# A change to a kernel

A Trainium2 kernel in raw Bass. Each change is traced through the code before it is run; then its result is given, and at the end why.

## The inputs

From the reference program:

~~~python
D_MODEL = 1024
BATCH = 1
SEQ = 256
DEPTH = 1
N_META = 16
EPS = 1e-6
MLA_HEADS = 8
Q_LORA = 384
KV_LORA = 256
QK_NOPE = 64
QK_ROPE = 32
V_DIM = 64
ROPE_BASE = 10000.0
Q_BLOCK = 128
LRU_WIDTH = D_MODEL
LRU_BLOCKS = 8
LRU_BW = LRU_WIDTH // LRU_BLOCKS
CONV_WIDTH = 4
LRU_C = 8.0
N_EXPERTS = 32
TOP_K = 4
D_FF = D_MODEL
SWIGLU_ALPHA = 1.702
SWIGLU_LIMIT = 7.0
EXPERT_BLOCK = 128
OFF_CQ = 0
OFF_CKV = OFF_CQ + Q_LORA
OFF_KR = OFF_CKV + KV_LORA
OFF_RX = OFF_KR + QK_ROPE
OFF_RG = OFF_RX + LRU_WIDTH
OFF_GATE = OFF_RG + LRU_WIDTH
D_IN = OFF_GATE + 2 * D_MODEL
kernel_name = 'hybrid_mla_rglru_moe_meta'
_drawn_inputs = setup_inputs
def setup_inputs(seed: int = 0) -> dict:
    key = jax.random.key(seed)
    ks = jax.random.split(key, 32)
    f32 = jnp.float32
    def nrm(k, shape, scale):
        return jax.random.normal(k, shape, f32) * scale
    def gain(k, shape):
        return 1.0 + 0.01 * jax.random.normal(k, shape, f32)
    L = DEPTH
    a0 = jax.random.uniform(ks[13], (L, LRU_WIDTH), f32, 0.9, 0.999)
    return {
        'x': nrm(ks[0], (BATCH, SEQ, D_MODEL), 1.0),
        'meta_tokens': nrm(ks[1], (N_META, D_MODEL), 1.0),
        'norm_mix_g': gain(ks[2], (L, D_MODEL)),
        'w_in': nrm(ks[3], (L, D_MODEL, D_IN), D_MODEL ** -0.5),
        'b_gate': nrm(ks[4], (L, 2 * D_MODEL), 0.02),
        'q_norm_g': gain(ks[5], (L, Q_LORA)),
        'w_uq': nrm(ks[6], (L, Q_LORA, MLA_HEADS * (QK_NOPE + QK_ROPE)), Q_LORA ** -0.5),
        'kv_norm_g': gain(ks[7], (L, KV_LORA)),
        'w_ukv': nrm(ks[8], (L, KV_LORA, MLA_HEADS * (QK_NOPE + V_DIM)), KV_LORA ** -0.5),
        'w_ao': nrm(ks[9], (L, MLA_HEADS * V_DIM, D_MODEL), (MLA_HEADS * V_DIM) ** -0.5),
        'conv_w': nrm(ks[10], (L, CONV_WIDTH, LRU_WIDTH), CONV_WIDTH ** -0.5),
        'conv_b': nrm(ks[11], (L, LRU_WIDTH), 0.02),
        'w_rg_a': nrm(ks[12], (L, LRU_BLOCKS, LRU_BW, LRU_BW), LRU_BW ** -0.5),
        'b_rg_a': nrm(ks[14], (L, LRU_WIDTH), 0.02),
        'w_rg_x': nrm(ks[15], (L, LRU_BLOCKS, LRU_BW, LRU_BW), LRU_BW ** -0.5),
        'b_rg_x': nrm(ks[16], (L, LRU_WIDTH), 0.02),
        'rg_lambda': jnp.log(a0) - jnp.log1p(-a0),
        'w_ro': nrm(ks[17], (L, LRU_WIDTH, D_MODEL), LRU_WIDTH ** -0.5),
        'w_out': nrm(ks[18], (L, D_MODEL, D_MODEL), D_MODEL ** -0.5),
        'norm_ffn_g': gain(ks[19], (L, D_MODEL)),
        'w_router': nrm(ks[20], (L, D_MODEL, N_EXPERTS), D_MODEL ** -0.5),
        'b_router': nrm(ks[21], (L, N_EXPERTS), 0.01),
        'w_up': nrm(ks[22], (L, N_EXPERTS, D_MODEL, 2 * D_FF), D_MODEL ** -0.5),
        'b_up': nrm(ks[23], (L, N_EXPERTS, 2 * D_FF), 0.02),
        'w_down': nrm(ks[24], (L, N_EXPERTS, D_FF, D_MODEL), D_FF ** -0.5),
        'b_down': nrm(ks[25], (L, N_EXPERTS, D_MODEL), 0.02),
        'norm_final_g': gain(ks[26], (D_MODEL,)),
    }
def setup_inputs(seed=0):
    import zlib
    import numpy as np
    out = dict(_drawn_inputs(seed))
    spreads = {}
    factors = {'b_gate': 3.245,
     'q_norm_g': 4.503,
     'kv_norm_g': 3.686,
     'b_rg_a': 33.802,
     'b_rg_x': 13.977,
     'b_up': 5.218,
     'b_down': 20.99,
     'norm_final_g': 176.431,
     'conv_b': 3.084,
     'norm_ffn_g': 3.097,
     'b_router': 4.33}
    for name, (base, spread) in spreads.items():
        noise = np.random.default_rng([zlib.crc32(name.encode()), seed]).standard_normal(out[name].shape)
        drawn = base * np.exp(spread * noise) if base else spread * noise
        out[name] = __import__('jax').numpy.asarray(drawn.astype(out[name].dtype))
    for name, factor in factors.items():
        out[name] = (out[name] * factor).astype(out[name].dtype)
    return out
~~~

## The kernel

This version passes the check below. Parts that the changes do not touch are left out, as marked.

~~~python
import math
from contextlib import ExitStack
import numpy as np
import concourse.bass as bass
from concourse import mybir
F32 = mybir.dt.float32
I32 = mybir.dt.int32
ALU = mybir.AluOpType
ACT = mybir.ActivationFunctionType
AX_X = mybir.AxisListType.X
P = 128
D = 1024
N_META = 16
SEQ = 256
T = SEQ + N_META
EPS = 1e-6
HEADS = 8
Q_LORA, KV_LORA = 384, 256
# ... lines 19 to 23 left out
E = 32
TOP_K = 4
# ... lines 26 to 30 left out
OFF_RX = OFF_KR + ROPE
OFF_RG = OFF_RX + D
OFF_GATE = OFF_RG + D
KT = D // P
QT = Q_LORA // P
KVT = KV_LORA // P
TT = SEQ // P
SCALE = (NOPE + ROPE) ** -0.5
GELU_C = math.sqrt(2.0 / math.pi)
MASKED = -3.0e38
SLOTS = 16
SLOT = 2048
CAP = 64
BLOCKS = SEQ // CAP
UNROLL = 4
PAIRED = (E - 12) // UNROLL
# ... lines 47 to 53 stand in the diff
            ("conv_b", 8), ("b_rg_a", 8), ("b_rg_x", 8), ("rg_lambda", 8), ("norm_ffn_g", 8)]
VEC_AT = {}
_n = 0
for _name, _rows in VEC_ROWS:
    VEC_AT[_name] = _n
    _n += _rows
NVEC = _n
CA = {}
_n = 0
for _name, _w in (("ones", 128), ("ident", 128), ("mask", 272), ("rot", 32), ("cos", T), ("sin", T), ("head", 2), ("fold", 32)):
    CA[_name] = (_n, _n + _w)
    _n += _w
NCA = _n
# ... lines 67 to 72 left out
def constants():
# ... lines 74 to 92 left out
    b[:, slice(*CB["slot_id"])] = np.arange(P) % CAP + 1
    n = np.arange(NCOL)
    b[:, slice(*CB["pick"])] = (n[None, :] % E == np.arange(P)[:, None] % E)
    b[:, slice(*CB["block_base"])] = CAP * (n // E)
    return a, b
def mixer_loads():
    loads = [("in", 0, 256), ("in", 256, 256), ("in", 512, 160), ("in", OFF_RX, 256), ("in", OFF_RG, 256),
             ("uq", 0, 384), ("uq", 384, 384), ("ukv", 0, 1024), ("gates", 0, 2)]
    for p in range(1, 4):
        loads += [("in", OFF_RX + 256 * p, 256), ("in", OFF_RG + 256 * p, 256), ("gates", 2 * p, 2)]
    loads += [("in", OFF_GATE + D + 256 * p, 256) for p in range(4)]
# ... lines 104 to 116 stand in the diff
        if kind == "gates":
            both = np.stack([g["w_rg_a"][0, a:a + w], g["w_rg_x"][0, a:a + w]], axis=0)
            flat = both.transpose(2, 0, 1, 3)
        else:
            m = g[{"in": "w_in", "ro": "w_ro", "uq": "w_uq", "ukv": "w_ukv", "ao": "w_ao", "out": "w_out"}[kind]][0]
            if kind == "uq":
                heads = m.reshape(Q_LORA, 2, HEADS // 2, QD)
# ... lines 124 to 130 stand in the diff
          norm_ffn_g, w_router, b_router, w_exp, b_up, b_down, norm_final_g, out):
    with ExitStack() as ctx:
        def sb(name, shape, dt=F32):
            return ctx.enter_context(nc.sbuf_tensor(name, shape, dt))
        def sem(name):
            return ctx.enter_context(nc.semaphore(name))
        ring = sb("ring", [P, SLOTS, SLOT])
        ca = sb("ca", [P, NCA])
        vec = sb("vec", [P, NVEC])
        small = sb("small", [P, 160])
        WORK = 22944
        SPARE = 32
        work = sb("work", [P, WORK])
        ps = ctx.enter_context(nc.psum_tensor("ps", [P, 8, 512], F32))
        at = [0]
        def view(n, start=None):
            a = at[0] if start is None else start
            if start is None:
                at[0] += n
            assert a + n <= WORK, (a, n)
            return work[:, a:a + n]
# ... lines 152 to 174 left out
        S = view(2 * 2 * T, gel_at + KT * SEQ + 256).rearrange("p (b h t) -> p b h t", b=2, h=2)
# ... lines 176 to 191 left out
        mT = view(KT * SEQ, rg_at).rearrange("p (k t) -> p k t", k=KT)
        UNIT = SPAN * SLOT
        LATE = SPARE + 4 * UNIT
# ... lines 195 to 197 left out
        X = view(TT * D, LATE + 2048).rearrange("p (i d) -> p i d", i=TT)
# ... lines 199 to 204 left out
        sel = view(2 * CAP, LATE + 4608).rearrange("p (b t) -> p b t", b=2)
# ... lines 206 to 209 left out
        actT2 = view(512, LATE + 4736).rearrange("p (j t) -> p j t", j=4)
        gpickT = view(TT * P, LATE + 5760).rearrange("p (i t) -> p i t", i=TT)
        wr = view(KT * E, LATE + 5760).rearrange("p (k e) -> p k e", k=KT)
        rank = view(TT * E, LATE + 5760).rearrange("p (i e) -> p i e", i=TT)
        pick = view(TT * P, LATE + 6016).rearrange("p (i u t) -> p i u t", i=TT, u=2)
        upper = view(P, LATE + 6016)
        logT = view(P, LATE + 6144)
        gpick = view(TT * P, LATE + 6272).rearrange("p (i t) -> p i t", i=TT)
        lgs = view(TT * (TOP_K + E), LATE + 6272).rearrange("p (i e) -> p i e", i=TT)
        lg = lgs[:, :, TOP_K:]
        brt = view(E, LATE + 6344)
# ... lines 221 to 226 stand in the diff
        topless = view(TT * (TOP_K + E), SPARE + 2 * UNIT + D).rearrange("p (i e) -> p i e", i=TT)
        late_ca = CA["mask"][0]
        posm = ca[:, late_ca:late_ca + TT * NCOL].rearrange("p (i n) -> p i n", i=TT)
        gate = ca[:, late_ca + 264:late_ca + 264 + TT * NCOL].rearrange("p (i n) -> p i n", i=TT)
        slot_id = ca[:, late_ca + 528:late_ca + 656]
        pick_e = ca[:, late_ca + 656:late_ca + 656 + NCOL]
        flag_i = sb("flag_i", [1, 1], I32)
        def ring_unit(j):
            s = (M0 + SPAN * j) % SLOTS
            return ring[:, s:s + SPAN, :].rearrange("p s n -> p (s n)")
# ... lines 237 to 248 left out
        ones = ca[:, slice(*CA["ones"])]
# ... lines 250 to 277 left out
        ss2 = col(2)
        ss2h = col(1)
        ssb = col(1)
        rs2 = col(2)
# ... lines 282 to 288 left out
        slot_loaded = [sem(f"slot_loaded{s}") for s in range(SLOTS)]
        unit_loaded = [sem(f"unit{r}_loaded") for r in range(2 * UNITS_E)]
        pair_loaded = [sem(f"pair{q}_loaded") for q in range(UNITS_E)]
        weights_used = sem("weights_used")
        const_in, vec_in_s, x_in_s = (
            sem(n) for n in ("const_in", "vec_in_s", "x_in_s"))
        xT_in_s = [sem(f"xT_in{c}") for c in range(4)]
        moe_in, bdn_in, gfin_in = (
            sem(n) for n in ("moe_in", "bdn_in", "gfin_in"))
        dve_chain = sem("dve_chain")
        softplus_in, sp_exp, hc_ready, consts_set = (
            sem(n) for n in ("softplus_in", "sp_exp", "hc_ready", "consts_set"))
        xsq_act, xsq_dve, xsum_done, xstd_done, xn_ready = (
            sem(n) for n in ("xsq_act", "xsq_dve", "xsum_done", "xstd_done", "xn_ready"))
        rstd_ready, rstd_done, sel0_ready, logits_read, xw_ready = (
            sem(n) for n in ("rstd_ready", "rstd_done", "sel0_ready", "logits_read", "xw_ready"))
        xs_read = sem("xs_read")
        proj_done, proj_read, lora_sq, lora_sum, lora_var = (
            sem(n) for n in ("proj_done", "proj_read", "lora_sq", "lora_sum", "lora_var"))
        lora_std, lora_ready, krot_done, qrot_done, rope_ready = (
            sem(n) for n in ("lora_std", "lora_ready", "krot_done", "qrot_done", "rope_ready"))
        scores_done, scores_read, rowmax_ready, exp_done, probs_ready = (
            sem(n) for n in ("scores_done", "scores_read", "rowmax_ready", "exp_done", "probs_ready"))
        probsT_done, probsT_ready, attn_done, attn_ready = (
            sem(n) for n in ("probsT_done", "probsT_ready", "attn_done", "attn_ready"))
        conv_ready, gelu_arg, gelu_tanh, gelu_free, lru_tanh = (
# ... lines 315 to 322 stand in the diff
            sem(n) for n in ("wr_ready", "hT_done", "hT_ready", "hT_ready2", "logits_done"))
        mask_ready, gexp_done, pos_done, logT_done, logT_ready, gate_ready = (
            sem(n) for n in ("mask_ready", "gexp_done", "pos_done", "logT_done", "logT_ready", "gate_ready"))
        gateT_done, flag_ready, pick_ready, route_ready = (
            sem(n) for n in ("gateT_done", "flag_ready", "pick_ready", "route_ready"))
        gather_done, xeT_ready, seeded, counts_read = (
            sem(n) for n in ("gather_done", "xeT_ready", "seeded", "counts_read"))
        gpickT_done, gpickT_ready, hidden_read, glu_ready, sig_done = (
            sem(n) for n in ("gpickT_done", "gpickT_ready", "hidden_read", "glu_ready", "sig_done"))
        lin_ready, act_ready, actT_done, actT_ready, y_ready = (
            sem(n) for n in ("lin_ready", "act_ready", "actT_done", "actT_ready", "y_ready"))
        turn2_done, turn2_ready, y2_ready, last_scat = (
            sem(n) for n in ("turn2_done", "turn2_ready", "y2_ready", "last_scat"))
        f_sumsq, f_std, f_rs, gained, fin_dve, fin_act, out_stored = (
            sem(n) for n in ("f_sumsq", "f_std", "f_rs", "gained", "fin_dve", "fin_act", "out_stored"))
        more_done = sem("more_done")
# ... lines 339 to 349 left out
        UNITS = [(g, b) for g in range(HEADS // 2) for b in range(TT)]
        NU = len(UNITS)
# ... lines 352 to 358 left out
        def _(spe):
            for c in (0, 2):
                spe.dma_start(xT[:, 2 * c:2 * c + 2, :], xT_in[:, 2 * c:2 * c + 2, :]).then_inc(xT_in_s[c], 16)
            spe.dma_start(vec[:, :], vec_in[:, :]).then_inc(vec_in_s, 16)
            for n, (kind, a, w) in enumerate(LOADS):
                s = n % SLOTS
                if n >= SLOTS:
                    spe.wait_ge(weights_used, n - SLOTS + 1)
                used = load_width(kind, w)
                spe.dma_start(ring[:, s, 0:used], w_mix[n, :, 0:used]).then_inc(slot_loaded[s], 16)
                if n == 5:
                    for k in range(TT):
                        spe.dma_start(X[:, k, :], x_in[0, P * k:P * k + P, :]).then_inc(x_in_s, 16)
            def fetch(n, c):
                r = UNITS_E * (n % 2) + c
                spe.dma_start(RING[r], w_exp[n, c // 2, :, UNIT * (c % 2):UNIT * (c % 2) + UNIT]).then_inc(unit_loaded[r], 16)
            def fetch_half(n, c, h):
                r = UNITS_E * (n % 2) + c
                a = UNIT * (c % 2) + SLOT * h
                spe.dma_start(RING[r][:, SLOT * h:SLOT * h + SLOT], w_exp[n, c // 2, :, a:a + SLOT]).then_inc(unit_loaded[r], 16)
            for c in range(6):
                if c == 5:
                    spe.wait_ge(proj_done, len(jobs))
# ... lines 382 to 393 stand in the diff
            fetch_half(1, 4, 1)
            spe.wait_ge(xn2_ready, TT + 1)
            fetch_half(1, 4, 0)
            for n in range(2, 8):
                for c in range(UNITS_E):
                    r = UNITS_E * (n % 2) + c
                    used = M0 + PER_EXPERT * (n - 2) + SPAN * c
                    if n < 4 and r in HALVED:
                        for h in range(SPAN):
                            spe.wait_ge(weights_used, used + h + 1)
                            fetch_half(n, c, h)
                    else:
                        spe.wait_ge(weights_used, used + SPAN)
# ... lines 407 to 410 left out
            with spe.Fori(0, PAIRED) as it:
                for u in range(UNROLL):
                    for p in range(3):
                        spe.wait_ge(weights_used, it * (UNROLL * PER_EXPERT) + (M0 + PER_EXPERT * (u + 6) + 4 * (p + 1)))
                        fetch_pair(it, u, p)
            for n, c in [(E - 4, c) for c in range(UNITS_E)] + [(E - 3, c) for c in range(UNITS_E)] \
                    + [(E - 2, c) for c in range(4)] + [(E - 1, c) for c in range(4)]:
                spe.wait_ge(weights_used, M0 + PER_EXPERT * (n - 2) + SPAN * (c + 1))
# ... lines 419 to 422 left out
            for t in range(4):
                spe.wait_ge(weights_used, M0 + PER_EXPERT * (E - 4) + KT + t + 1)
                fetch_part(4 + t // 2, E - 2, t, 0, SLOT).then_inc(slot_loaded[12 + t], 16)
            for t in range(4):
                spe.wait_ge(weights_used, M0 + PER_EXPERT * (E - 3) + KT + t + 1)
                if t < 3:
                    fetch_part(10 + t // 2, E - 1, t, 0, SLOT).then_inc(slot_loaded[8 + t], 16)
                else:
                    fetch_part(11, E - 1, t, 0, SLOT // 2).then_inc(slot_loaded[11], 16)
                    fetch_part(11, E - 1, t, SLOT // 2, SLOT).then_inc(slot_loaded[7], 16)
            spe.wait_ge(flag_ready, 1)
            over = spe.value_load(flag_i[0:1, 0:1], min_val=0, max_val=1)
            with spe.If(over > 0):
                with spe.Fori(0, BLOCKS - 1) as j:
                    with spe.Fori(0, E) as e:
                        spe.wait_ge(weights_used, j * (E * PER_EXPERT) + e * PER_EXPERT + (M0 + E * PER_EXPERT))
                        for c in range(UNITS_E):
                            spe.dma_start(RING[c], w_exp[e, c // 2, :, UNIT * (c % 2):UNIT * (c % 2) + UNIT])\
                               .then_inc(slot_loaded[c], 16)
                spe.wait_ge(more_done, (BLOCKS - 1) * E + 1)
            spe.wait_ge(gather_done, E)
            spe.dma_start(gfin, norm_final_g.rearrange("(a d) -> a d", a=1).broadcast_to([P, D])).then_inc(gfin_in, 16)
            for i, c, ready, count in ((0, 0, fin_dve, 1), (0, 1, fin_dve, 2), (1, 0, fin_dve, 3)):
                spe.wait_ge(ready, count)
                spe.dma_start(out[0, P * i:P * i + P, 512 * c:512 * c + 512], fin[:, i, 512 * c:512 * c + 512])\
                   .then_inc(out_stored, 16)
            spe.wait_ge(out_stored, 16 * 2 * TT)
        @block.tensor
        def _(pe):
            owed = [0]
            def settle(ins):
                if owed[0]:
                    ins.then_inc(weights_used, owed[0])
                    owed[0] = 0
            def slot_of(n):
                return n % SLOTS
            def wait_load(n):
                s = slot_of(n)
                pe.wait_ge(slot_loaded[s], 16 * (n // SLOTS + 1))
            def wslot(n, k):
                return ring[:, slot_of(n), :].rearrange("p (k n) -> p k n", k=k)
            load_at = {}
# ... lines 465 to 475 left out
            def project(job, c, width, lo, hi, part=0, last=False, rows=xnT):
# ... lines 477 to 479 left out
                wv = ring[:, slot_of(n), 0:KT * w].rearrange("p (k n) -> p k n", k=KT)
# ... lines 481 to 506 left out
            wv = wslot(load_at[("in", 0)], KT)
# ... lines 508 to 527 left out
            wv = ring[:, slot_of(n), 0:KT * w].rearrange("p (k n) -> p k n", k=KT)
# ... lines 529 to 547 left out
            for t in range(6):
# ... lines 549 to 551 left out
                wv = ring[:, slot_of(n), 0:QT * 384].rearrange("p (k n) -> p k n", k=QT)
# ... lines 553 to 563 left out
            wv = wslot(n, KVT)
# ... lines 565 to 601 left out
            def attention_step(s):
# ... lines 603 to 614 left out
                if s >= 2:
# ... lines 616 to 618 left out
                    if r >= 1:
                        pe.wait_ge(attn_ready, r)
# ... lines 621 to 641 left out
            def lru_gates(p):
                n = load_at[("gates", 2 * p)]
                wait_load(n)
                wv = ring[:, slot_of(n), 0:4 * P].rearrange("p (g k n) -> p g k n", g=2, k=2)
# ... lines 646 to 666 left out
            def branch_begin():
                d = n_out[0]
                n_out[0] += 1
                if d == 0:
                    pe.wait_ge(attn_ready, NU)
                if d >= 2:
                    pe.wait_ge(branch_read, d - 1)
                return (7, 3)[d % 2]
            def recurrent_output(p):
                n = load_at[("ro", 256 * p)]
                wait_load(n)
                wv = wslot(n, KT)
                if p == 0:
                    pe.wait_ge(recurrence_done, 4)
                for i in range(2):
# ... lines 682 to 687 left out
                    ins.then_inc(branch_done, 1)
# ... lines 689 to 696 left out
            for g in range(2):
                for i in range(4 * g, 4 * g + 4):
                    project(("ga", i), OFF_GATE + P * i, P, N_META, T, last=(i % 2 == 1))
                n = load_at[("ao", 512 * g)]
                wait_load(n)
                wv = wslot(n, 4)
                pe.wait_ge(attn_ready, NU)
                for i in range(4):
                    b = branch_begin()
                    for k in range(4):
                        ins = nc.tensor.matmul(ps[:, b, 0:SEQ], wv[:, k, P * i:P * i + P], oT[:, k, :],
                                               start=(k == 0), stop=(k == 3))
                        if k == 0:
                            settle(ins)
# ... lines 711 to 717 stand in the diff
                ins.then_inc(hT_done, 1)
            def router(i):
                pe.wait_ge(hT_ready, i + 1)
                for k in range(KT):
                    if k == 4:
                        pe.wait_ge(hT_ready2, i + 1)
                    q = E * (k % 4)
                    ins = nc.tensor.matmul(ps[q:q + E, 0, 0:P], wr[:, k, :], hT[:, k, :], start=(k < 4), stop=(k >= 4))
                ins.then_inc(logT_done, 1)
            def fold(i):
# ... lines 728 to 761 stand in the diff
                    nc.tensor.matmul(ps[CAP * c:CAP * c + CAP, b, :], sel[E * q:E * q + E, par, :],
                                     bup[E * q:E * q + E, :], start=True, stop=False)
            def seed(i, c):
                return nc.tensor.matmul(ps[:, 4 + 2 * i + c, :], ident, X[:, i, 512 * c:512 * c + 512], start=True, stop=True)
            seed(0, 0)
            router(1)
            seed(0, 1)
            fold(1)
            seed(1, 0)
# ... lines 771 to 777 left out
            nc.tensor.matmul(ps[:, 3, 0:E], ones, selm[:, 1, :], start=False, stop=True).then_inc(pos_done, 1)
            pe.wait_ge(sel0_ready, 1)
# ... lines 780 to 797 left out
            def up(u, unit_of, at_start, between):
                for k in range(KT):
# ... lines 800 to 806 left out
                    ins.then_inc(weights_used, 1)
# ... lines 808 to 814 left out
            def down_step(wd, t, turned, bank):
                wv = wd.rearrange("p (k n) -> p k n", k=2)
# ... lines 817 to 823 left out
            def down(n, unit_of):
                for t in range(4):
# ... lines 826 to 830 left out
                    ins.then_inc(weights_used, 1)
# ... lines 832 to 997 left out
            wv = part(10, 3).rearrange("p (k n) -> p k n", k=2)
# ... lines 999 to 1031 left out
        def _(act):
# ... lines 1033 to 1044 left out
            def read(job):
                n = JOB[job]
                kind, i = job
# ... lines 1048 to 1096 left out
                else:
                    if i >= 4:
                        act.wait_ge(branch_read, 4 + i + 1)
                    ins = nc.scalar.activation(ta[:, i % 4, :], ps[:, b, 0:SEQ], ACT.Tanh, bias=hbg[:, i:i + 1], scale=0.5)
                ins.then_inc(proj_read, 1)
            def attention_read(s):
                if s >= 2:
# ... lines 1104 to 1106 left out
                    nc.scalar.activation(oT[:, g, P * b:P * b + P], ps[:, 3, 0:P], ACT.Copy).then_inc(attn_ready, 1)
# ... lines 1108 to 1125 left out
            def moe_loads(job):
                kind, i = job
                if kind == "gr" and i < 4:
                    c, b = i % 2, i // 2
                    act.dma_start(bup[E * i:E * i + E, :], b_up[0, :, F * b + 512 * c:F * b + 512 * c + 512]).then_inc(moe_in, 16)
                if job == ("gr", 4):
                    act.dma_start(wr, w_router[0].rearrange("(k p) e -> p k e", p=P)).then_inc(moe_in, 16)
                if job == ("gr", 5):
                    act.dma_start(brt, b_router[0:1, :].broadcast_to([P, E])).then_inc(moe_in, 16)
                if job == ("gr", 6):
                    act.dma_start(upper, cb_in[:, slice(*CB["upper"])]).then_inc(moe_in, 16)
                if job == ("gr", 7):
                    act.dma_start(block_base, cb_in[:, slice(*CB["block_base"])]).then_inc(moe_in, 16)
                if job == ("ga", 0):
                    act.wait_ge(attn_ready, NU)
                    act.dma_start(gffn, norm_ffn_g[0:1, :].broadcast_to([P, D])).then_inc(moe_in, 16)
                if job == ("ga", 1):
                    act.dma_start(slot_id, cb_in[:, slice(*CB["slot_id"])]).then_inc(moe_in, 16)
                if job == ("ga", 2):
                    act.dma_start(pick_e, cb_in[:, slice(*CB["pick"])]).then_inc(moe_in, 16)
            def gelu(p):
                act.wait_ge(gelu_arg, p + 1)
                nc.scalar.activation(ug, ug, ACT.Tanh, scale=GELU_C).then_inc(gelu_tanh, 1)
            def decay(p):
# ... lines 1150 to 1152 left out
                for k in range(2):
                    i = 2 * p + k
                    nc.scalar.activation(av[:, k, :], tr[:, k, :], ACT.Exp, bias=hc[:, i:i + 1], scale=hc[:, i:i + 1])
                    nc.scalar.activation(th[:, k, :], tr[:, k, :], ACT.Tanh, bias=nhc[:, i:i + 1],
                                         scale=nhc[:, i:i + 1])
                    ins = nc.scalar.activation(tr[:, k, :], tr[:, k, :], ACT.Exp, bias=hc2[:, i:i + 1],
                                               scale=hc2[:, i:i + 1])
                ins.then_inc(lru_tanh, 1)
            def input_scale(p):
                act.wait_ge(lru_arg, p + 1)
                nc.scalar.activation(th, th, ACT.Sqrt, scale=0.25).then_inc(lru_sqrt, 1)
            for job in jobs:
# ... lines 1165 to 1169 left out
                    nc.scalar.activation(rk, rk, ACT.Sqrt).then_inc(lora_std, 1)
                if job == ("k", 0):
                    gelu(0)
                if job[0] == "ri" and job[1] % 2 == 1:
                    decay(job[1] // 2)
                    if job[1] > 1:
                        gelu(job[1] // 2)
                if job in step_after:
                    attention_read(step_after[job])
                    attention_exp(step_after[job])
# ... lines 1180 to 1186 stand in the diff
                act.wait_ge(logT_done, i + 1)
                nc.scalar.activation(logT, ps[:, 0, 0:P], ACT.Copy).then_inc(logT_ready, 1)
            act.wait_ge(h_half, 2)
            nc.scalar.activation(sqx[:, 0, :], X[:, 0, :], ACT.Square, accum_out=ss2[:, 0:1]).then_inc(h_sumsq, 1)
# ... lines 1191 to 1199 stand in the diff
            act.wait_ge(h_sumsq, 3)
            act.wait_ge(h_var, 2)
            nc.scalar.activation(rs2[:, 1:2], ss2h, ACT.Sqrt, bias=ssb, scale=1.0 / D).then_inc(h_std, 1)
            read_logT(1)
            act.wait_ge(mask_ready, TT)
            for i in range(TT):
                nc.scalar.activation(lg[:, i, :], lg[:, i, :], ACT.Exp, bias=nm1[:, i:i + 1]).then_inc(gexp_done, 1)
            def read_gather(h, bank):
                nc.scalar.activation(xeT[:, 4 * h:4 * h + 4, :], ps[:, bank, :].rearrange("p (j t) -> p j t", j=4),
                                     ACT.Copy).then_inc(xeT_ready, 1)
            def read_route(turned, bank):
# ... lines 1211 to 1222 left out
            act.wait_ge(hT_done, 2 * TT)
            for c in range(2):
                act.dma_start(y[CAP * c:CAP * c + E, :], b_down[0, :, 512 * c:512 * c + 512]).then_inc(bdn_in, 16)
# ... lines 1226 to 1229 left out
            def even(n):
                act.wait_ge(glu_ready, n + 1)
                nc.scalar.activation(sg, hg, ACT.Sigmoid, scale=ALPHA).then_inc(sig_done, 1)
# ... lines 1233 to 1235 left out
                act.wait_ge(weights_used, n * PER_EXPERT + (M0 + PER_EXPERT))
                nc.scalar.activation(y, ps[:, 3, :], ACT.Copy).then_inc(y_ready, 1)
            def odd(n):
# ... lines 1239 to 1241 left out
                nc.scalar.activation(sg, hg, ACT.Sigmoid, scale=ALPHA).then_inc(sig_done, 1)
# ... lines 1243 to 1246 left out
                act.wait_ge(weights_used, n * PER_EXPERT + (M0 + PER_EXPERT))
# ... lines 1248 to 1250 left out
            nc.scalar.activation(sg, hg, ACT.Sigmoid, scale=ALPHA).then_inc(sig_done, 1)
# ... lines 1252 to 1257 left out
            act.wait_ge(weights_used, M0 + 2 * PER_EXPERT)
# ... lines 1259 to 1267 left out
            nc.scalar.activation(sg, hg, ACT.Sigmoid, scale=ALPHA).then_inc(sig_done, 1)
# ... lines 1269 to 1272 left out
            nc.scalar.activation(sg, hg, ACT.Sigmoid, scale=ALPHA).then_inc(sig_done, 1)
# ... lines 1274 to 1276 left out
            act.wait_ge(weights_used, M0 + E * PER_EXPERT - 2 * SPAN)
            nc.scalar.activation(y, ps[:, 3, :], ACT.Copy).then_inc(y_ready, 1)
            with act.If(over > 0):
                with act.Fori(0, BLOCKS - 1) as j:
                    with act.Fori(0, E) as e:
# ... lines 1282 to 1290 left out
                        nc.scalar.activation(sg, hg, ACT.Sigmoid, scale=ALPHA).then_inc(sig_done, 1)
# ... lines 1292 to 1312 left out
        def _(dve):
            chain = [0]
            def link(ins):
                chain[0] += 1
                ins.then_inc(dve_chain, 1)
                dve.wait_ge(dve_chain, chain[0])
# ... lines 1319 to 1432 left out
            for j in range(4):
                V.tensor_tensor(qh[NOPE:QD, j:HEADS:4, :], qrope[ROPE * j:ROPE * j + ROPE, :, :],
                                ropeu[ROPE * j:ROPE * j + ROPE, :, :], ALU.add).then_inc(rope_ready, 1)
            def gelu_end(p):
                dve.wait_ge(gelu_tanh, p + 1)
                V.scalar_tensor_tensor(out=gel[:, 2 * p:2 * p + 2, :], in0=ug, scalar=1.0, in1=xg,
                                       op0=ALU.add, op1=ALU.mult).then_inc(gelu_free, 1)
            def recur_arg(p):
# ... lines 1441 to 1443 left out
                V.scalar_tensor_tensor(out=th, in0=tr, scalar=1.0, in1=th, op0=ALU.add, op1=ALU.mult).then_inc(lru_arg, 1)
# ... lines 1445 to 1453 left out
            def softmax_in(s):
# ... lines 1455 to 1460 left out
                V.scalar_tensor_tensor(out=S[:, k, :, 0:w], in0=ps[:, 4:6, 0:w], scalar=SCALE,
                                       in1=maskc[:, T - w:T].rearrange("p (a t) -> p a t", a=1).broadcast_to([P, 2, w]),
                                       op0=ALU.mult, op1=ALU.add).then_inc(scores_read, 1)
# ... lines 1464 to 1482 left out
            def merge_rec(i):
                dve.wait_ge(proj_read, JOB[("gr", i)] + 1)
                dve.wait_ge(branch_done, i + 1)
                V.scalar_tensor_tensor(out=mT[:, i, :], in0=mT[:, i, :], scalar=1.0, in1=ps[:, (7, 3)[i % 2], 0:SEQ],
                                       op0=ALU.add, op1=ALU.mult).then_inc(branch_read, 1)
            def merge_attn(i):
                dve.wait_ge(proj_read, JOB[("ga", i)] + 1)
                dve.wait_ge(branch_done, KT + i + 1)
                link(V.scalar_tensor_tensor(out=ta[:, i % 4, :], in0=ta[:, i % 4, :], scalar=1.0,
                                            in1=ps[:, (7, 3)[i % 2], 0:SEQ], op0=ALU.add, op1=ALU.mult))
                V.tensor_tensor(mT[:, i, :], mT[:, i, :], ta[:, i % 4, :], ALU.add).then_inc(branch_read, 1)
            gelu_end(0)
            for job in jobs[JOB[("ra", 0)]:JOB[("ga", 0)]]:
                kind, i = job
# ... lines 1497 to 1502 left out
                if kind == "rx":
                    if i % 2 == 0 and i > 2:
                        gelu_end(i // 2 - 1)
                    if i % 2 == 1:
                        recur(i // 2 - 1)
                    conv(i)
                if kind == "rg" and i % 2 == 1:
                    gelu_arg_of(i // 2)
                if job == ("gr", 1):
# ... lines 1512 to 1519 stand in the diff
                return V.tensor_tensor(pick, at_slot, wanted, ALU.is_equal)
            def route(n):
                for i in range(TT):
                    ins = V.tensor_scalar(gpick[:, i, :], slot_id, posm[:, i, bass.ds(n, 1)], gate[:, i, bass.ds(n, 1)],
                                          ALU.is_equal, ALU.mult)
                return ins
            def select(n, par):
                return V.tensor_scalar(sel[:, par, :], ones[:, 0:CAP], pick_e[:, bass.ds(n, 1)], None, ALU.mult)
            t8 = top8.rearrange("p (i k) -> p i k", i=TT)
            def logits(i):
                dve.wait_ge(logits_done, i + 1)
                link(V.scalar_tensor_tensor(out=lg[:, i, :], in0=ps[:, 1, E * i:E * i + E], scalar=rs2[:, i:i + 1], in1=brt,
                                            op0=ALU.mult, op1=ALU.add))
                if i == 1:
                    dve.sem_inc(logits_read, 1)
                link(V.max(t8[:, i, :], lgs[:, i, :]))
            def choose(i):
                link(V.match_replace(topless[:, i, :], t8[:, i, :], lgs[:, i, :], MASKED))
                V.tensor_tensor(selm[:, i, :], topless[:, i, TOP_K:], lg[:, i, :], ALU.not_equal).then_inc(mask_ready, 1)
# ... lines 1539 to 1576 stand in the diff
            normed(1, 512, D)
            dve.wait_ge(mask_ready, TT)
            dve.wait_ge(pos_done, 1)
            link(V.scalar_tensor_tensor(out=rank, in0=ps[:, 2, 0:TT * E].rearrange("p (i e) -> p i e", i=TT), scalar=1.0,
                                        in1=selm, op0=ALU.add, op1=ALU.mult))
            V.tensor_tensor(pick, slot_id.rearrange("p (i u t) -> p i u t", i=1, u=2).broadcast_to([P, TT, 2, CAP]),
                            rank[:, :, 0:2].rearrange("p i (u t) -> p i u t", t=1).broadcast_to([P, TT, 2, CAP]),
                            ALU.is_equal).then_inc(pick_ready, 2)
            for j in range(BLOCKS + 1):
                w = min(E, NCOL - E * j)
# ... lines 1587 to 1607 left out
            def activation(n, used):
                dve.wait_ge(weights_used, used)
# ... lines 1610 to 1648 left out
            dve.wait_ge(weights_used, M0 + E * PER_EXPERT)
# ... lines 1650 to 1666 left out
            V.reciprocal(rsf[:, 0:1], rsf[:, 0:1]).then_inc(f_rs, 1)
# ... lines 1668 to 1703 left out
~~~

## The check

Each version is built for the chip and then run in the instruction-level simulator with its race detector on. The run must end, and the outputs must be finite and agree with the reference within bounds. A version can fail by a data race, a semaphore race, a deadlock, NaN or inf, wrong values, a read of memory that it has not written, or a refusal by the build. The simulator fills memory that was never written with NaN and refuses most reads of bytes that still belong to an earlier tile.

## Change 1, to the kernel above

~~~diff
--- before.py
+++ after.py
@@ -47,7 +47,7 @@
 PER_EXPERT = 12
 SPAN = 2
 HALVED = (0, 1, 2, 3, 4, 5, 10, 11)
-SECOND_HALVED = (8, 9, 10)
+SECOND_HALVED = (7, 8, 9, 10, 11)
 UNITS_E = PER_EXPERT // SPAN
 NCOL = E * BLOCKS + UNROLL
 VEC_ROWS = [("norm_mix_g", 8), ("q_norm_g", 3), ("kv_norm_g", 2), ("b_gate", 16), ("conv_w", 32),
@@ -104,13 +104,14 @@
     loads += [("ro", 256 * p, 256) for p in range(4)]
     for h in range(2):
         loads += [("in", OFF_GATE + 512 * h, 256), ("in", OFF_GATE + 512 * h + 256, 256), ("ao", 512 * h, 512)]
-    loads += [("out", 2 * r, 2) for r in range(4)]
+    loads += [("out", n, 512) for n in range(4)]
     return loads
+OUT_BLOCKS = ((1, 1), (1, 0), (0, 0), (0, 1))
 LOADS = mixer_loads()
 M0 = len(LOADS)
 MIX_LANDINGS = [len(range(s, M0, SLOTS)) for s in range(SLOTS)]
 def load_width(kind, w):
-    return {"in": KT * w, "ro": KT * w, "uq": QT * w, "ukv": KVT * w, "ao": 4 * w, "out": 2 * D, "gates": 4 * P}[kind]
+    return {"in": KT * w, "ro": KT * w, "uq": QT * w, "ukv": KVT * w, "ao": 4 * w, "out": 4 * w, "gates": 4 * P}[kind]
 def pack_mixer(g):
     packed = np.zeros((M0, P, SLOT), np.float32)
     for n, (kind, a, w) in enumerate(LOADS):
@@ -124,7 +125,11 @@
                 m = np.concatenate([heads[..., :NOPE].reshape(Q_LORA, 2, -1), heads[..., NOPE:].reshape(Q_LORA, 2, -1)], axis=2)
                 m = m.reshape(Q_LORA, HEADS * QD)
             m = m.reshape(-1, P, m.shape[1]).transpose(1, 0, 2)
-            flat = m[:, a:a + w, :] if kind == "out" else m[:, :, a:a + w]
+            if kind == "out":
+                r, c = OUT_BLOCKS[a]
+                flat = m[:, 4 * r:4 * r + 4, 512 * c:512 * c + 512]
+            else:
+                flat = m[:, :, a:a + w]
         packed[n, :, :load_width(kind, w)] = flat.reshape(P, -1)
     return packed
 def layer(nc, x_in, xT_in, vec_in, ca_in, cb_in, w_mix,
@@ -221,6 +226,18 @@
         block_base = view(NCOL, LATE + 6376)
         assert LATE + 6528 <= WORK
         counts = view(E, 0)
+        def out_block(n):
+            s = (M0 - 4 + n) % SLOTS
+            return ring[:, s, :].rearrange("p (k n) -> p k n", k=4)
+        w22, w21, w11, w12 = (out_block(n) for n in range(4))
+        w12_22 = view(SLOT, SPARE + UNIT).rearrange("p (k n) -> p k n", k=4)
+        w21_11 = view(SLOT, SPARE + UNIT + SLOT).rearrange("p (k n) -> p k n", k=4)
+        w11_22 = view(SLOT, SPARE + 3 * UNIT).rearrange("p (k n) -> p k n", k=4)
+        m11, m12 = mT[:, 0:4, 0:P], mT[:, 4:8, 0:P]
+        m21, m22 = mT[:, 0:4, P:SEQ], mT[:, 4:8, P:SEQ]
+        m11_22 = view(512, LATE + 1024).rearrange("p (k t) -> p k t", k=4)
+        m11_12 = view(512, LATE + 1536).rearrange("p (k t) -> p k t", k=4)
+        m21_22 = ca[:, CA["mask"][0]:CA["mask"][0] + 512].rearrange("p (k t) -> p k t", k=4)
         y2 = hg
         gpickT2 = view(TT * P, LATE + 3072).rearrange("p (i t) -> p i t", i=TT)
         gffn = view(D, SPARE + 2 * UNIT)
@@ -315,8 +332,10 @@
             sem(n) for n in ("conv_ready", "gelu_arg", "gelu_tanh", "gelu_free", "lru_tanh"))
         lru_arg, lru_sqrt, recurrence_done = (
             sem(n) for n in ("lru_arg", "lru_sqrt", "recurrence_done"))
-        branch_done, branch_read, out_done, h_half, h_sumsq = (
-            sem(n) for n in ("branch_done", "branch_read", "out_done", "h_half", "h_sumsq"))
+        branch_done, branch_read, h_half, h_sumsq = (
+            sem(n) for n in ("branch_done", "branch_read", "h_half", "h_sumsq"))
+        wsum_ready, msum_ready, product_done = (
+            sem(n) for n in ("wsum_ready", "msum_ready", "product_done"))
         h_var, h_std, xn2_ready = (
             sem(n) for n in ("h_var", "h_std", "xn2_ready"))
         wr_ready, hT_done, hT_ready, hT_ready2, logits_done = (
@@ -382,12 +401,15 @@
                     fetch(1, 0)
                 spe.wait_ge(weights_used, M0 - SLOTS + SPAN * (c + 1))
                 fetch(0, c)
-                if c == 0:
-                    spe.wait_ge(attn_ready, NU)
-                    fetch(1, 1)
                 if c == 2:
                     spe.wait_ge(branch_done, KT)
-                    fetch(1, 5)
+                    fetch_half(1, 5, 1)
+            spe.wait_ge(product_done, 1)
+            fetch_half(1, 1, 0)
+            spe.wait_ge(product_done, 2)
+            fetch_half(1, 1, 1)
+            spe.wait_ge(product_done, 3)
+            fetch_half(1, 5, 0)
             for h in range(4):
                 spe.wait_ge(weights_used, M0 - 4 + h + 1)
                 fetch_half(1, 2 + h // SPAN, h % SPAN)
@@ -711,7 +733,7 @@
                     ins.then_inc(branch_done, 1)
                 owed[0] += 1
             def turn_h(i, c):
-                pe.wait_ge(h_half, 2 * i + c + 1)
+                pe.wait_ge(h_half, ((2, 1), (3, 4))[i][c])
                 for k in range(4 * c, 4 * c + 4):
                     ins = nc.tensor.transpose(ps[:, 4 + 2 * i + c, P * (k % 4):P * (k % 4) + P],
                                               X[:, i, P * k:P * k + P], ident)
@@ -728,34 +750,37 @@
                 pe.wait_ge(logT_ready, i + 1)
                 nc.tensor.matmul(ps[:, 1, E * i:E * i + E], logT, pick_e[:, 0:E], start=True, stop=True).then_inc(logits_done, 1)
             pe.wait_ge(proj_read, len(jobs))
-            pe.wait_ge(branch_read, 15)
-            for i in range(TT):
-                for r in range(4):
-                    n = load_at[("out", 2 * r)]
-                    if i == 0:
-                        wait_load(n)
-                        if r == 3:
-                            pe.wait_ge(branch_read, 16)
-                    wv = wslot(n, 2)
-                    for k in range(2):
-                        for c in range(2):
-                            ins = nc.tensor.matmul(ps[:, 2 * i + c, :], mT[:, 2 * r + k, P * i:P * i + P],
-                                                   wv[:, k, 512 * c:512 * c + 512],
-                                                   start=(r == 0 and k == 0), stop=(r == 3 and k == 1))
-                            if i == 0 and k == 0 and c == 0:
-                                settle(ins)
-                    if i == 1:
-                        ins.then_inc(weights_used, 1)
-                        if r == 2:
-                            turn_h(0, 0)
-                            turn_h(0, 1)
-                if i == 0:
-                    ins.then_inc(out_done, 1)
+            pe.wait_ge(wsum_ready, 5)
+            def product(bank, m, w, lo=0, hi=4):
+                for k in range(lo, hi):
+                    ins = nc.tensor.matmul(ps[:, bank, :], m[:, k, :], w[:, k, :], start=(k == 0), stop=(k == 3))
+                    if k == 0:
+                        settle(ins)
+                return ins
+            pe.wait_ge(branch_read, KT + 4)
+            product(4, m11, w12_22).then_inc(product_done, 1)
+            pe.wait_ge(branch_read, 2 * KT)
+            product(5, m22, w21_11).then_inc(product_done, 1)
+            pe.wait_ge(msum_ready, 1)
+            product(6, m11_22, w11_22).then_inc(product_done, 1)
+            pe.wait_ge(msum_ready, 2)
+            product(0, m11_12, w22).then_inc(weights_used, 1)
+            pe.wait_ge(msum_ready, 3)
+            product(1, m12, w21, 0, 2)
+            turn_h(0, 1)
+            product(1, m12, w21, 2, 4).then_inc(weights_used, 1)
+            pe.wait_ge(msum_ready, 4)
+            product(2, m21_22, w11, 0, 2)
+            turn_h(0, 0)
+            product(2, m21_22, w11, 2, 4).then_inc(weights_used, 1)
+            pe.wait_ge(msum_ready, 5)
+            product(3, m21, w12, 0, 2)
+            turn_h(1, 0)
+            product(3, m21, w12, 2, 4).then_inc(weights_used, 1)
             pe.wait_ge(wr_ready, 1)
             router(0)
-            turn_h(1, 0)
+            turn_h(1, 1)
             fold(0)
-            turn_h(1, 1)
             def up_bias(par):
                 for q in range(4):
                     c, b = q % 2, q // 2
@@ -1180,7 +1205,7 @@
                 if (job[0] == "rx" and job[1] % 2 == 0 and job[1] > 1) or job == ("gr", 0):
                     input_scale(3 if job[0] == "gr" else job[1] // 2 - 1)
             def read_hT(i):
-                act.wait_ge(hT_done, 2 * i + 1)
+                act.wait_ge(hT_done, 2 + i)
                 nc.scalar.activation(hT[:, 0:4, :], ps[:, 4 + 2 * i, :].rearrange("p (k t) -> p k t", k=4),
                                      ACT.Copy).then_inc(hT_ready, 1)
             def read_logT(i):
@@ -1191,9 +1216,9 @@
             read_hT(0)
             act.wait_ge(h_var, 1)
             nc.scalar.activation(rs2[:, 0:1], ss2[:, 0:1], ACT.Sqrt).then_inc(h_std, 1)
-            read_logT(0)
             act.wait_ge(h_half, 3)
             nc.scalar.activation(sqx[:, 1, 0:512], X[:, 1, 0:512], ACT.Square, accum_out=ss2[:, 1:2]).then_inc(h_sumsq, 1)
+            read_logT(0)
             read_hT(1)
             act.wait_ge(h_half, 4)
             nc.scalar.activation(sqx[:, 1, 512:1024], X[:, 1, 512:1024], ACT.Square, accum_out=ss2h).then_inc(h_sumsq, 1)
@@ -1512,8 +1537,23 @@
                     recur(3)
             for i in range(KT):
                 merge_rec(i)
+            for n in range(4):
+                s = (M0 - 4 + n) % SLOTS
+                dve.wait_ge(slot_loaded[s], 16 * ((M0 - 4 + n) // SLOTS + 1))
+            dve.wait_ge(attn_ready, NU)
+            V.tensor_tensor(w12_22, w12, w22, ALU.subtract).then_inc(wsum_ready, 1)
+            V.tensor_tensor(w21_11, w21, w11, ALU.subtract).then_inc(wsum_ready, 1)
+            V.tensor_tensor(w11_22, w11, w22, ALU.add).then_inc(wsum_ready, 1)
+            V.tensor_tensor(w21, w21, w22, ALU.add).then_inc(wsum_ready, 1)
+            V.tensor_tensor(w12, w11, w12, ALU.add).then_inc(wsum_ready, 1)
             for i in range(KT):
                 merge_attn(i)
+            dve.wait_ge(branch_read, 2 * KT)
+            V.tensor_tensor(m11_22, m11, m22, ALU.add).then_inc(msum_ready, 1)
+            V.tensor_tensor(m11_12, m11, m12, ALU.add).then_inc(msum_ready, 1)
+            V.tensor_tensor(m12, m12, m22, ALU.subtract).then_inc(msum_ready, 1)
+            V.tensor_tensor(m21_22, m21, m22, ALU.add).then_inc(msum_ready, 1)
+            V.tensor_tensor(m21, m21, m11, ALU.subtract).then_inc(msum_ready, 1)
             def pick_tokens(n):
                 at_slot = slot_id.rearrange("p (i u t) -> p i u t", i=1, u=2).broadcast_to([P, TT, 2, CAP])
                 wanted = posm[:, :, bass.ds(n, 2)].rearrange("p i (u t) -> p i u t", t=1).broadcast_to([P, TT, 2, CAP])
@@ -1539,38 +1579,53 @@
             def normed(i, lo, hi):
                 V.scalar_tensor_tensor(out=xn2[:, i, lo:hi], in0=X[:, i, lo:hi], scalar=rs2[:, i:i + 1], in1=gffn[:, lo:hi],
                                        op0=ALU.mult, op1=ALU.mult).then_inc(xn2_ready, 1)
-            dve.wait_ge(x_in_s, 16 * TT)
-            for i in range(TT):
-                if i == 0:
-                    dve.wait_ge(out_done, 1)
-                else:
-                    dve.wait_ge(weights_used, M0)
-                for c in range(2):
-                    xi = X[:, i, 512 * c:512 * c + 512]
-                    ins = V.scalar_tensor_tensor(out=xi, in0=ps[:, 2 * i + c, :], scalar=0.5, in1=xi,
-                                                 op0=ALU.mult, op1=ALU.add)
-                    ins.then_inc(h_half, 1)
-                if i == 0:
-                    dve.wait_ge(moe_in, 16 * 11)
-                    g8 = vec[:, VEC_AT["norm_ffn_g"]:VEC_AT["norm_ffn_g"] + KT].rearrange("p (k a) -> p k a", a=1)
-                    V.tensor_tensor(wr, wr, g8.broadcast_to([P, KT, E]), ALU.mult).then_inc(wr_ready, 1)
-                    V.tensor_scalar(sel[:, 0, :], ones[:, 0:CAP], pick_e[:, 0:1], None, ALU.mult)\
-                     .then_inc(sel0_ready, 1)
-                    V.memset(lgs[:, :, 0:TOP_K], -MASKED)
-                    dve.wait_ge(h_sumsq, 1)
-                    V.tensor_scalar(ss2[:, 0:1], ss2[:, 0:1], 1.0 / D, EPS, ALU.mult, ALU.add).then_inc(h_var, 1)
-                else:
-                    dve.wait_ge(h_sumsq, 2)
-                    V.tensor_scalar(ssb, ss2[:, 1:2], 1.0 / D, EPS, ALU.mult, ALU.add).then_inc(h_var, 1)
-                    logits(0)
-                dve.wait_ge(hT_done, 2 * i + 2)
+            def add_half(i, c, bank, scale):
+                xi = X[:, i, 512 * c:512 * c + 512]
+                return V.scalar_tensor_tensor(out=xi, in0=ps[:, bank, :], scalar=scale, in1=xi, op0=ALU.mult, op1=ALU.add)
+            def copy_hT(i, done):
+                dve.wait_ge(hT_done, done)
                 V.tensor_copy(hT[:, 4:8, :], ps[:, 5 + 2 * i, :].rearrange("p (k t) -> p k t", k=4))\
                  .then_inc(hT_ready2, 1)
-                if i == 1:
-                    choose(0)
-                dve.wait_ge(h_std, i + 1)
-                link(V.reciprocal(rs2[:, i:i + 1], rs2[:, i:i + 1]))
-                normed(i, 0, D if i == 0 else 512)
+            dve.wait_ge(moe_in, 16 * 11)
+            g8 = vec[:, VEC_AT["norm_ffn_g"]:VEC_AT["norm_ffn_g"] + KT].rearrange("p (k a) -> p k a", a=1)
+            V.tensor_tensor(wr, wr, g8.broadcast_to([P, KT, E]), ALU.mult).then_inc(wr_ready, 1)
+            V.tensor_scalar(sel[:, 0, :], ones[:, 0:CAP], pick_e[:, 0:1], None, ALU.mult)\
+             .then_inc(sel0_ready, 1)
+            V.memset(lgs[:, :, 0:TOP_K], -MASKED)
+            dve.wait_ge(x_in_s, 16 * TT)
+            dve.wait_ge(product_done, 1)
+            add_half(0, 1, 4, 0.5)
+            link(add_half(1, 1, 4, 0.5))
+            dve.wait_ge(product_done, 2)
+            add_half(0, 0, 5, 0.5)
+            link(add_half(1, 0, 5, 0.5))
+            dve.wait_ge(product_done, 3)
+            add_half(0, 0, 6, 0.5)
+            link(add_half(1, 1, 6, 0.5))
+            dve.wait_ge(weights_used, M0 - 3)
+            add_half(0, 1, 0, 0.5).then_inc(h_half, 1)
+            link(add_half(0, 0, 0, -0.5))
+            copy_hT(0, 1)
+            dve.wait_ge(weights_used, M0 - 2)
+            add_half(0, 0, 1, 0.5).then_inc(h_half, 1)
+            dve.wait_ge(h_sumsq, 1)
+            V.tensor_scalar(ss2[:, 0:1], ss2[:, 0:1], 1.0 / D, EPS, ALU.mult, ALU.add).then_inc(h_var, 1)
+            dve.wait_ge(h_std, 1)
+            link(V.reciprocal(rs2[:, 0:1], rs2[:, 0:1]))
+            dve.wait_ge(weights_used, M0 - 1)
+            add_half(1, 0, 2, 0.5).then_inc(h_half, 1)
+            link(add_half(1, 1, 2, -0.5))
+            normed(0, 0, D)
+            dve.wait_ge(h_sumsq, 2)
+            V.tensor_scalar(ssb, ss2[:, 1:2], 1.0 / D, EPS, ALU.mult, ALU.add).then_inc(h_var, 1)
+            dve.wait_ge(weights_used, M0)
+            add_half(1, 1, 3, 0.5).then_inc(h_half, 1)
+            copy_hT(1, 4)
+            logits(0)
+            choose(0)
+            dve.wait_ge(h_std, 2)
+            link(V.reciprocal(rs2[:, 1:2], rs2[:, 1:2]))
+            normed(1, 0, 512)
             logits(1)
             V.tensor_scalar(nm1.rearrange("p (i k) -> p i k", k=1), t8[:, :, TOP_K:TOP_K + 1], -1.0, None, ALU.mult)
             choose(1)
~~~

### Trace

1. The hunks in order.
- `SECOND_HALVED` gains 7 and 11.
- The four "out" loads become 512-column blocks of four K-tiles, with `OUT_BLOCKS`, `load_width` and the packing changed to match.
- New views appear: `w22..w12` in ring slots, `w12_22`, `w21_11` and `w11_22` in work units 1 and 3, `m11_22` and `m11_12` at LATE+1024 and LATE+1536, and `m21_22` in `ca`.
- `out_done` goes; `wsum_ready`, `msum_ready` and `product_done` arrive.
- SP fetches r=7 and r=11 by halves.
- PE gets seven products in banks 4, 5, 6, 0, 1, 2, 3 with transposes between them.
- `turn_h`, `read_hT` and the ACT order change.
- DVE gets weight sums, m sums and the `add_half` sequence.

2. Packing. The load count is 9+9+4+4+6+4 = 36, so M0 = 36. The out loads are n = 32..35, in slots 0..3. `m[:, 4*r:4*r+4, 512*c:...]` is [P,4,512] = 2048 = SLOT, and `load_width` gives 4·512 = 2048. `out_block(n)` gives slots 0..3 as w22, w21, w11, w12, matching (1,1), (1,0), (0,0), (0,1). DVE waits for 16·(32//16+1) = 48, the third landing.

3. Does the algebra hold?
- Bank 4 is m11(w12−w22), added to C12 and C22.
- Bank 5 is m22(w21−w11), to C11 and C21.
- Bank 6 is (m11+m22)(w11+w22), to C11 and C22.
- Bank 0 is (m11+m12)w22, to +C12 and −C11.
- Bank 1 is (m12−m22)(w21+w22), to C11.
- Bank 2 is (m21+m22)w11, to +C21 and −C22.
- Bank 3 is (m21−m11)(w11+w12), to C22.

This is Strassen's scheme. C11 expands to m11w11+m12w21, and C22 to m21w12+m22w22. The `add_half` indices agree: (0,1),(1,1) from 4; (0,0),(1,0) from 5; (0,0),(1,1) from 6; (0,1),−(0,0) from 0; (0,0) from 1; (1,0),−(1,1) from 2; (1,1) from 3. All carry 0.5.

4. In-place sums. `w21` is overwritten after `w21_11` has read it, and `w12` after `w12_22`; w11 and w22 stay intact. `m12` is overwritten after `m11_12` reads it, and `m21` after `m21_22`; m11 and m22, which PE reads in the first two products, are never written. PE waits `wsum_ready` 5 before any product and the matching `msum_ready` before each later one. No sum reads an earlier sum's result, so no read-after-write lacks a wait. The read of fresh mT is closed by `dve.wait_ge(branch_read, 2 * KT)`, and `ta` to mT uses `link`. All operands start at partition 0, so the quadrant warning does not apply.

5. Where do the weight sums land? The removed fetches show that unit 7's memory was free at `attn_ready` NU with `weights_used` 22, and r=11's at `branch_done` KT. DVE arrives after `merge_rec(7)`, which waited `branch_done` 8, and after `attn_ready`. That r=7 is work unit 1 and r=11 is unit 3 rests on left-out RING lines. The new halves fit it: product_done 1 frees (1,1,0), 2 frees (1,1,1), 3 frees (1,5,0), and half (1,5,1) is untouched by `w11_22`, only 2048 wide.

6. The m sums. LATE+1024..2048 ends where X begins. Who else owns it rests on left-out lines. If `sqx` or `xn2` lie there, `sqx[:, 0, :]` comes at h_half 2, after `weights_used` M0−2, so the products from banks 6 and 0 are complete. `m21_22` covers 512 columns from `late_ca`, and `slot_id` starts at 528, so the early DMA is safe. Mask, rot and cos are dead after attention. `posm` and `gate` are built after `pos_done`.

7. PSUM. Bank 4 last held scores, read by DVE before the merges, and PE waits `branch_read` 12. Bank 3 held the d=15 branch; the m sums follow branch_read 16. `turn_h(0,1)` writes bank 5 after h_half 1, whose add follows `link(add_half(1, 0, 5, ...))`. `turn_h(0,0)` writes bank 4 after h_half 2, and `turn_h(1,0)` bank 6 after h_half 3, both past their linked reads. Router(0) writes bank 0, whose second read is linked before h_half 2. Fold writes bank 1, read by the h_half 2 instruction itself. Bank 2's second read is linked before h_half 4, awaited by `turn_h(1,1)`. The split groups in banks 1, 2 and 3 resume at k=2 with start false, and the transposes go to other banks, so by the Trainium skill's page "PSUM — Partial Sum Buffer" their bits are untouched.

8. Waits by number. Before product bank 0, `weights_used` reaches 32, the last owed one through `settle` on the first product. Then come 33, 34, 35, 36.
- PE: 33; half of product 1; h_half 1 gives hT_done 1; 34; half of product 2; h_half 2 gives hT_done 2; 35; half of product 3; h_half 3 gives hT_done 3; 36; router(0); h_half 4 gives hT_done 4; fold(0).
- DVE: 33 gives h_half 1; hT_done 1 copied; 34 gives h_half 2; h_sumsq 1; h_var 1; h_std 1; 35 gives h_half 3; h_sumsq 2; h_var 2; 36 gives h_half 4; hT_done 4; logits_done 1; h_std 2.
- ACT: h_half 2, hT_done 2, h_var 1, h_half 3, logT_done 1, hT_done 3, h_half 4, h_var 2.

Does ACT's `read_logT(0)` block anything? Router(0) needs only hT_ready 1, hT_ready2 1 and wr_ready, all earlier. h_half 4 does not need ACT past h_sumsq 2. No cycle.

9. hT reuse. ACT overwrites hT[0:4] after `logT_done` 1, so router(0) has finished; DVE overwrites hT[4:8] after hT_done 4, which PE issues after router(0). `read_logT(0)` ahead of `read_hT(1)` supplies the ACT side. `logT` itself is rewritten after router(1), which follows fold(0).

10. X updates. (0,1) is written from 4 and then 0, with `link(add_half(1, 1, 4, 0.5))` between; DVE is strict FIFO. (0,0) goes 5, 6, 0, 1, each followed by a link before the next. (1,1) goes 4, 6, 2, 3, linked each time. ACT squares X[1,0:512] at h_half 3, after bank 2's add; the concurrent write is to the other half.

11. SP. Slots 0..3 are refilled at 33..36, matching w22, w21, w11 and w12. Out loads 32..35 need `weights_used` 17..20, reached before the branches, so DVE's new slot waits cannot hold PE in a cycle. `unit_loaded[7]` and `[11]` now gain 32 for expert 1. The consumer counts are left out; r=11 arrives half 1 first, as r=10 already does with r=10 in `SECOND_HALVED`, so the tuple describes it the same way.

12. `wr`, `sel` and `lgs` preparation moved ahead of the products, with `moe_in` at 4+7 = 11 increments, all issued by ACT in the jobs. `out_done` has no printed reader left.

13. Weighing: no fault was found in the printed lines. The riskiest new access is DVE writing `w12_22`, `w21_11` and `w11_22` over attention and branch memory, with SP refilling it afterwards. It is closed by `dve.wait_ge(attn_ready, NU)` after `merge_rec`, and by the `product_done` waits. Remaining doubt lies in left-out views around LATE+1024 and in the unit counts. A pass is forecast.

Verdict before the run: it passes the check (chance of passing: 83 in 100).

### Result

The version failed with a data race.

~~~text
PsumBankConflict: PSUM bank conflict (core 0): PE WRITE(ps) and the earlier DVE READ(ps) both use PSUM bank 1, partitions 0-31, and nothing orders them: the earlier instruction is DVE instruction #275 and engine PE is only synchronized with DVE instructions through #274.
Prior Instruction I-4076 : DVE TensorScalarPtr wait:S[logits_done]>=1 out=[dt.float32@work_set+22692:[[22944, 128], [1, 32]]] in=[dt.float32@ps_set+512:[[4096, 128], [1, 32]], dt.float32@small_set+110:[[160, 128], [1, 1]], dt.float32@work_set+22760:[[22944, 128], [1, 32]]] op0=AluOpType.mult reverse0=False op1=AluOpType.add reverse1=False apply_transpose=False is_tensor_scalar_addr=False is_scalar_tensor_tensor=True is_tensor_tensor_scan=False negate_second_output=False  update:S[dve_chain]++1
Current Instruction I-1386 :  PE Matmult wait:S[logT_ready]>=2 out=[dt.float32@ps_set+544:[[4096, 128], [1, 32]]] in=[dt.float32@ca_set+912:[[1138, 128], [1, 32]], dt.float32@work_set+22560:[[22944, 128], [1, 128]]] start_tensor_calc=True stop_tensor_calc=True tile_size=(128, 128) tile_position=(0, 0)  update:S[logits_done]++1
~~~

## Trying a fix

The message sets DVE's read of bank 1, columns 0 to 31, in `logits(0)` against PE's write of columns 32 to 63 in `fold(1)`. Disjoint columns still share the bank. PE knows DVE only through #274, which is `copy_hT(1, 4)`, whose `hT_ready2` 2 releases `router(1)`; #275 is the read. `logT_ready` 2 comes from ACT after `logT_done` 2 and carries nothing about #275. Before the change `logits(0)` stood ahead of the second `hT_ready2` increment, so `router(1)` came after the read. The change put `copy_hT(1, 4)` first. With both in bank 1, the read must again precede an increment that PE awaits before `fold(1)`. Swapping the two calls supplies this with no new semaphore. Step 7 checked bank 1 for the product's read only. `fold(0)` is covered by `h_half` 4.

~~~diff
--- before.py
+++ after.py
@@ -1621,6 +1621,6 @@
             dve.wait_ge(weights_used, M0)
             add_half(1, 1, 3, 0.5).then_inc(h_half, 1)
+            logits(0)
             copy_hT(1, 4)
-            logits(0)
             choose(0)
             dve.wait_ge(h_std, 2)
~~~

`router(1)` waits `hT_ready2` 2, now after the linked read of bank 1, so `fold(1)` is ordered. No deadlock follows: `logits_done` 1 needs `fold(0)`, which needs `h_half` 4, `logT_ready` 1 and both halves of hT for `router(0)`, all available before the moved copy. No count changes. The remaining risk is a second fault in left-out views or consumer counts for units 7 and 11, which the first may have hidden. Chance of passing: 84 in 100.

The patched version passed the check.

The run confirms that the swap removes this report and that no second fault stood behind it, in the simulator, since the patched version was not run on a chip. It cures the fault: the awaited increment again follows the read. It gives up an overlap, because the second hT copy now waits for `fold(0)` and for both instructions of `logits(0)`. `router(1)` stood behind `fold(0)` in PE's own order already; what it newly waits for is `logits(0)`. A wait for `mask_ready` 1 in `fold(1)` would order the pair too.

## Why change 1 failed

The deciding rule is in the Trainium skill's page "PSUM — Partial Sum Buffer": two engines are kept apart by bank and quadrant, so disjoint columns still collide. Before the change the second trip of the old loop protected these lines, since DVE passed the read before the copy that releases `router(1)`.

On a chip nothing orders the pair either; if they overlap, `PSUM_COLLISION` and wrong read data follow. Whether the timing overlaps was not run.

The trace in hindsight. Step 7 failed: "Fold writes bank 1, read by the h_half 2 instruction itself." It never asked which wait puts the later `fold(1)` after `logits(0)`.

Step 8 listed PE only up to "fold(0)" and DVE up to "logits_done 1; h_std 2", so DVE's list held the conflicting read but PE's list ended before the conflicting write. Its own DVE list showed hT_done 4 ahead of logits_done 1, which is the order that the patched version swaps back. Step 9 named `router(1)` for the reuse of `logT` alone, and drew nothing from it for bank 1. Step 13 then found no fault in the printed lines and left its doubt to the left-out views and the unit counts, though the fault stood in the printed lines.

The printed code was enough: the removed loop has `logits(0)` before `dve.wait_ge(hT_done, 2 * i + 2)` and the copy, and the one DVE count that `router` awaits is `pe.wait_ge(hT_ready2, i + 1)`. The Strassen algebra, load counts and linked X updates in steps 2, 3 and 10 hold on recount.

To carry over. When a change moves a PSUM read after an instruction whose increment another engine awaits, find that engine's next access to the same bank and quadrant, disjoint columns included, and name the wait that still covers the read. Follow both engines through the second call of helpers such as `fold` and `logits`.
